# A change to a kernel

A Trainium2 kernel in Tile for eight cores. Each change is traced through the code before it is run; then its result is given, and at the end why.

## The inputs

From the reference program:

~~~python
D_MODEL = 2048
BATCH = 1
SEQ = 256
DEPTH = 1
CHUNK = 64
HEAD_DIM = 64
SWA_HEADS = (D_MODEL // 2) // HEAD_DIM
SWA_KV_HEADS = 2
SWA_GROUP = SWA_HEADS // SWA_KV_HEADS
WINDOW = 128
WINDOW_CHUNKS = WINDOW // CHUNK
BAND = WINDOW_CHUNKS * CHUNK
SB_HEADS = (D_MODEL // 2) // HEAD_DIM
SB_BLOCK = 128
NUM_BUCKETS = 32
MAX_DISTANCE = 128
W_QA = SWA_HEADS * HEAD_DIM
W_KVA = SWA_KV_HEADS * HEAD_DIM
W_SB = SB_HEADS * HEAD_DIM
MIX_WIDTH = W_QA + W_SB
IN_WIDTH = W_QA + 2 * W_KVA + 3 * W_SB
SPLITS = (W_QA, W_QA + W_KVA, W_QA + 2 * W_KVA, W_QA + 2 * W_KVA + W_SB, W_QA + 2 * W_KVA + 2 * W_SB)
D_FF = -(-8 * D_MODEL // (3 * 256)) * 256
N_MOD = 6
EPS = 1e-6
kernel_name = "hybrid_swa_sink_stickbreak_adaln_block"
_drawn_inputs = setup_float32
def setup_float32(seed: int = 0) -> dict:
    key = jax.random.key(0)
    ks = jax.random.split(key, 20)
    f32 = jnp.float32
    nrm = lambda k, shape, s: jax.random.normal(k, shape, f32) * s
    return {
        "x": nrm(ks[0], (BATCH, SEQ, D_MODEL), 1.0),
        "c": nrm(ks[1], (BATCH, D_MODEL), 1.0),
        "w_ada": nrm(ks[2], (DEPTH, D_MODEL, N_MOD * D_MODEL), 0.5 * D_MODEL ** -0.5),
        "b_ada": nrm(ks[3], (DEPTH, N_MOD * D_MODEL), 0.01),
        "g_mix": 1.0 + nrm(ks[4], (DEPTH, D_MODEL), 0.02),
        "w_in": nrm(ks[5], (DEPTH, D_MODEL, IN_WIDTH), D_MODEL ** -0.5),
        "b_in": nrm(ks[6], (DEPTH, IN_WIDTH), 0.02),
        "rel_bias": nrm(ks[7], (NUM_BUCKETS, SWA_HEADS), 0.5),
        "sinks": nrm(ks[8], (DEPTH, SWA_HEADS), 1.0),
        "g_out_a": 1.0 + nrm(ks[9], (DEPTH, W_QA), 0.02),
        "g_out_b": 1.0 + nrm(ks[10], (DEPTH, W_SB), 0.02),
        "w_o": nrm(ks[11], (DEPTH, MIX_WIDTH, D_MODEL), MIX_WIDTH ** -0.5),
        "b_o": nrm(ks[12], (DEPTH, D_MODEL), 0.02),
        "g_ffn": 1.0 + nrm(ks[13], (DEPTH, D_MODEL), 0.02),
        "w_gate": nrm(ks[14], (DEPTH, D_MODEL, D_FF), D_MODEL ** -0.5),
        "w_up": nrm(ks[15], (DEPTH, D_MODEL, D_FF), D_MODEL ** -0.5),
        "w_down": nrm(ks[16], (DEPTH, D_FF, D_MODEL), D_FF ** -0.5),
        "g_final": 1.0 + nrm(ks[17], (D_MODEL,), 0.02),
    }
def setup_float32(seed=0):
    import zlib
    import numpy as np
    out = dict(_drawn_inputs(seed))
    spreads = {}
    factors = {'b_ada': 3.798,
     'g_mix': 8.0,
     'b_in': 3.714,
     'sinks': 8.0,
     'g_out_a': 8.0,
     'g_out_b': 8.0,
     'b_o': 8.0,
     'g_ffn': 8.0,
     'g_final': 2.838}
    for name, (base, spread) in spreads.items():
        noise = np.random.default_rng([zlib.crc32(name.encode()), seed]).standard_normal(out[name].shape)
        drawn = base * np.exp(spread * noise) if base else spread * noise
        out[name] = __import__('jax').numpy.asarray(drawn.astype(out[name].dtype))
    for name, factor in factors.items():
        out[name] = (out[name] * factor).astype(out[name].dtype)
    return out
def setup_inputs():
    return {k: jnp.asarray(v).astype(jnp.bfloat16) for k, v in setup_float32(0).items()}
~~~

## The kernel

This version passes the check below.

~~~python
import math
import numpy as np
import ml_dtypes
import concourse.bass as bass
from concourse import mybir
BF = mybir.dt.bfloat16
F32 = mybir.dt.float32
F16 = mybir.dt.float16
AF = mybir.ActivationFunctionType
OP = mybir.AluOpType
AX = mybir.AxisListType
ALL = ("core_a", "core_b", "hbm")
EPS = 1e-6
def input_shard_spec():
    return {
        "x": (None, None, ALL),
        "g_mix": (None, ALL),
        "w_in": (None, ALL, None),
        "rel_bias": (None, ALL),
        "sinks": (None, ALL),
        "g_out_a": (None, ALL),
        "g_out_b": (None, ALL),
        "w_o": (None, None, ALL),
        "b_o": (None, ALL),
        "g_ffn": (None, ALL),
        "w_gate": (None, None, ALL),
        "w_up": (None, None, ALL),
        "w_down": (None, ALL, None),
        "g_final": (ALL,),
    }
def t5_bucket(rel):
    n = np.abs(rel)
    nf = np.maximum(n, 1).astype(np.float32)
    scale = np.float32(math.log(128 / 8))
    large = 8 + (np.log(nf / np.float32(8)) / scale * np.float32(8)).astype(np.int32)
    large = np.minimum(large, 15)
    return (rel > 0).astype(np.int32) * 16 + np.where(n < 8, n, large)
def build_consts():
    p = np.arange(128)
    c = {}
    c["ident"] = np.eye(128)
    c["ones"] = np.ones((128, 128))
    c["negtri"] = -(p[:, None] > p[None, :]).astype(np.float32)
    c["negones"] = -np.ones((128, 128))
    c["mneg"] = np.where(p[:, None] < p[None, :], 0.0, -30000.0)
    z = np.zeros((128, 136))
    z[p, 7 + (p % 16) * 8] = 1
    c["zsel"] = z
    c["ma"] = (p[:, None] // 8 == p[None, :] // 8).astype(np.float32)
    c["selk"] = ((p[:, None] == p[None, :] % 64) & (p[:, None] < 64)).astype(np.float32)
    rel = np.arange(320) - 191
    er = np.zeros((128, 320))
    bucket = t5_bucket(rel)
    ok = (rel >= -127) & (rel <= 127)
    er[bucket[ok], np.arange(320)[ok]] = 1
    c["er"] = er
    kp = np.arange(-64, 128)
    q = p[:, None]
    valid = np.where(q < 64, kp[None, :] < 64, kp[None, :] >= 0)
    c["smask"] = np.where(valid, 0.0, -1e30)
    off, cols = {}, 0
    for k, v in c.items():
        off[k] = (cols, v.shape[1])
        cols += v.shape[1]
    return np.concatenate([c[k] for k in c], axis=1).astype(ml_dtypes.bfloat16), off
def kernel(tc, ins, outs):
    nc = tc.nc
    G = [list(range(8))]
    cnp, coff = build_consts()
    cdram = nc.inline_tensor(cnp, name="consts")
    ET = mybir.EngineType
    from contextlib import ExitStack
    with ExitStack() as es:
        es.enter_context(tc.manual_schedule())
        sb = es.enter_context(tc.sbuf_pool(name="sb", bufs=1))
        pp = es.enter_context(tc.psum_pool(name="pp", bufs=8))
        dr = es.enter_context(tc.tile_pool(name="dr", bufs=1, space=bass.MemoryType.DRAM))
        sb4 = es.enter_context(tc.sbuf_pool(name="sb4", bufs=5))
        sbs = es.enter_context(tc.sbuf_pool(name="sbs", bufs=3))
        def T(shape, dt, name):
            return sb.tile(shape, dt, name=name)
        def TB(shape, dt, name):
            return sb4.tile(shape, dt, name=name, tag="big")
        def TS(shape, dt, name, tag):
            return sbs.tile(shape, dt, name=name, tag=tag)
        def bank(dt=F32):
            n = 512 if dt == F32 else 1024
            return pp.tile([128, n], dt, name="ps", tag="ps")
        def mm(out, lhsT, rhs, start, stop):
            nc.tensor.matmul(out, lhsT, rhs, start=start, stop=stop, skip_group_check=True)
        cst = T([128, cnp.shape[1]], BF, "cst")
        def C(name, lo=0, hi=None):
            o, n = coff[name]
            return cst[:, o + lo:o + (n if hi is None else hi)]
        ident = C("ident")
        onesb = C("ones")
        x_own = T([128, 2, 256], BF, "x_own")
        ccol = T([128, 16], BF, "ccol")
        ada1 = [TB([128, 4, 2, 256], BF, f"ada1{q}") for q in range(4)]
        sbw = es.enter_context(tc.sbuf_pool(name="sbw", bufs=1))
        w_in = sbw.tile([128, 2, 4352], BF, name="w_in", tag="wA")
        ada2 = sbw.tile([128, 16, 3, 256], BF, name="ada2", tag="wbig")
        adag = T([128, 16, 256], BF, "adag")
        w_o = T([128, 16, 256], BF, "w_o")
        rows1 = T([14, 128], BF, "rows1")
        rows2 = T([9, 128], BF, "rows2")
        vrow = T([1, 192], BF, "vrow")
        relb = T([32, 2], BF, "relb")
        sink = T([128, 2], BF, "sink")
        st1_r = T([128, 8, 2], F32, "st1_r")
        rkv = T([128, 8, 256], F16, "rkv")
        rqa = T([128, 8, 256], F16, "rqa")
        rqs = T([128, 8, 256], F16, "rqs")
        rks = T([128, 8, 256], F16, "rks")
        rvs = T([128, 8, 256], F16, "rvs")
        og = [T([128, 8, 260], BF, f"og{t}") for t in range(2)]
        yg = [T([128, 8, 260], BF, f"yg{t}") for t in range(2)]
        x1r = [T([128, 256], BF, f"x1r{t}") for t in range(2)]
        gr = T([128, 512], BF, "gr")
        rD = [r[:].bitcast(BF).rearrange("p r f -> p (r f)") for r in (rks, rvs)]
        fin = [rqa[:].bitcast(BF), rqs[:].bitcast(BF)]
        recvs = [r[:] for r in (st1_r, rkv, rqa, rqs, rks, rvs, *og, *yg, *x1r, gr)]
        NR = len(recvs)
        cc = es.enter_context(tc.collective(replica_groups=G, shared_outs=recvs, sems=NR + 9))
        sem_iter = iter(cc.sems)
        def bcast(dst, src, **kw):
            sem = next(sem_iter)
            inc = cc.remote_dma_broadcast_einops(dst, src, remote_sem=sem, **kw)
            cc.wait_inc(sem, inc, acquire=[dst])
        def gather(dst, src):
            bcast(dst, src, repeat="R p f -> S p R f")
        def gather_bits(dst, src):
            sem = next(sem_iter)
            I32 = mybir.dt.int32
            inc = cc.remote_dma_broadcast_einops(dst.bitcast(I32), src.bitcast(I32), remote_sem=sem, repeat="R p f -> S p R f")
            cc.wait_inc(sem, inc, acquire=[dst])
        def a2a_tok(dst, src, pat):
            bcast(dst, src, rearrange=pat, sizes={"S": 8})
        spid = nc.sync.partition_id()
        gpid = nc.gpsimd.partition_id()
        nc.scalar.dma_start(out=x_own[:], in_=ins["x"][0].rearrange("(t p) d -> p t d", p=128))
        nc.scalar.dma_start(out=ccol[:], in_=ins["c"][0].rearrange("(p k) -> p k", p=128))
        nc.scalar.dma_start(out=relb[:], in_=ins["rel_bias"][:, :])
        nc.scalar.dma_start(out=cst[:], in_=cdram[:, :])
        nc.scalar.preload_act_table_set("natural_log_exp_and_others")
        warm = T([128, 512], BF, "warm")
        nc.vector.memset(warm[:], 1.0)
        wps = bank()
        def warm_up(n):
            for i in range(n):
                mm(wps[:], warm[:, 0:128], warm[:], True, True)
        warm_up(8)
        qaZ = T([128, 2, 256], F16, "qaZ")
        qsZ = T([128, 2, 256], F16, "qsZ")
        nc.vector.memset(qaZ[:], 0.0)
        nc.vector.memset(qsZ[:], 0.0)
        pn = T([128, 2, 2, 256], F16, "pn")
        nc.vector.memset(pn[:, 1, :, 0:64], 0.0)
        onesf = T([128, 128], F32, "onesf")
        nc.vector.memset(onesf[:], 1.0)
        nhalf = T([128, 2], F32, "nhalf")
        nc.vector.memset(nhalf[:], -0.5)
        epsc = T([128, 1], F32, "epsc")
        nc.vector.memset(epsc[:], EPS)
        st1 = T([128, 2], F32, "st1")
        for t in range(2):
            junk = TS([128, 256], F32, f"junkx{t}", "junk")
            nc.vector.scalar_tensor_tensor(out=junk[:], in0=x_own[:, t, :], scalar=1.0, in1=x_own[:, t, :], op0=OP.mult, op1=OP.mult, accum_out=st1[:, t:t + 1])
        cact = T([128, 16], F16, "cact")
        ce = T([128, 16], F32, "ce")
        nc.scalar.activation(out=ce[:], in_=ccol[:], func=AF.Exp, scale=-1.0)
        nc.vector.tensor_scalar(ce[:], ce[:], 1.0, None, OP.add)
        nc.vector.reciprocal(out=ce[:], in_=ce[:])
        nc.vector.tensor_tensor(out=cact[:], in0=ce[:], in1=ccol[:], op=OP.mult)
        hist = []
        depth = [4]
        SYNC = mybir.DependencyInfo(mybir.DependencyClass.Sync, mybir.DependencyReason.DATA)
        def ld(out, in_):
            i = nc.sync.dma_start(out=out, in_=in_)
            if len(hist) >= depth[0]:
                tc.add_manual_dep(i.ins, hist[-depth[0]].ins.name, SYNC, reason="prefetch depth")
            hist.append(i)
        adav = ins["w_ada"][0].rearrange("(p k) (j c) -> p k j c", p=128, j=6)
        for q in range(4):
            for j in range(2):
                ld(ada1[q][:, :, j, :], adav[:, 4 * q:4 * q + 4, j, bass.ds(spid * 256, 256)])
        relB = T([32, 2, 128], BF, "relB")
        nc.vector.tensor_copy(out=relB[:], in_=relb[:].unsqueeze(2).to_broadcast([32, 2, 128]))
        trow = T([128, 320, 2], BF, "trow")
        for h in range(2):
            ps = bank()
            mm(ps[:, 0:320], relB[:, h, :], C("er")[0:32, :], True, True)
            nc.vector.tensor_copy(out=trow[:, :, h], in_=ps[:, 0:320])
        warm_up(3)
        skew = dr.tile([128 * 640], BF, name="skew")
        nc.sync.dma_start(out=skew[:].rearrange("(p f) -> p f", p=128), in_=trow[:].rearrange("p u h -> p (u h)"))
        winv = ins["w_in"][0].rearrange("(b p) c -> p b c", p=128)
        for lo, hi in ((1280, 2304), (2304, 3328), (1024, 1280), (0, 1024), (3328, 4352)):
            if hi - lo > 256:
                for b in range(2):
                    ld(w_in[:, b, lo:hi], winv[:, b, lo:hi])
            else:
                ld(w_in[:, :, lo:hi], winv[:, :, lo:hi])
            if lo == 1280:
                bsk = T([128, 192, 2], BF, "bsk")
                nc.sync.dma_start(out=bsk[:].rearrange("p k h -> p (k h)"), in_=skew[254:254 + 128 * 638].rearrange("(p f) -> p f", p=128)[:, 0:384])
        def ld_ada2(j):
            for q in range(4):
                ld(ada2[:, 4 * q:4 * q + 4, j, :], adav[:, 4 * q:4 * q + 4, 2 + j, bass.ds(spid * 256, 256)])
        def r2(ap):
            return ap.rearrange("o (b p) -> (o b) p", p=128)
        gq = nc.gpsimd
        badv = ins["b_ada"][0].rearrange("(j c) -> j c", j=6)
        gq.dma_start(out=rows1[0:2, :], in_=r2(ins["g_mix"][:, :]))
        for b in range(2):
            gq.dma_start(out=rows1[2 + 6 * b:8 + 6 * b, :], in_=badv[:, bass.ds(gpid * 256 + 128 * b, 128)])
        gather(st1_r[:], st1[:])
        kv = gpid // 4
        bq = ins["b_in"][0]
        b3 = bq[1280:4352].rearrange("(j c) -> j c", j=3)
        gq.dma_start(out=rows2[0:3, :], in_=b3[:, bass.ds(gpid * 128, 128)])
        gq.dma_start(out=rows2[3:4, :], in_=ins["b_in"][:, bass.ds(gpid * 128, 128)])
        gq.dma_start(out=rows2[4:5, 0:64], in_=ins["b_in"][:, bass.ds(kv * 64 + 1024, 64)])
        gq.dma_start(out=rows2[4:5, 64:128], in_=ins["b_in"][:, bass.ds(kv * 64 + 1024, 64)])
        gq.dma_start(out=vrow[:, 0:64], in_=ins["b_in"][:, bass.ds(kv * 64 + 1152, 64)])
        gq.dma_start(out=vrow[:, 64:192], in_=ins["b_in"][:, bass.ds(gpid * 128 + 3328, 128)])
        gq.dma_start(out=rows2[5:6, :], in_=ins["g_out_a"][:, :])
        gq.dma_start(out=rows2[6:7, :], in_=ins["g_out_b"][:, :])
        gq.dma_start(out=rows2[7:9, :], in_=r2(ins["g_ffn"][:, :]))
        gq.dma_start(out=sink[:], in_=ins["sinks"][:, :].to_broadcast([128, 2]))
        bo_bc = T([128, 256], BF, "bo_bc")
        gsend = T([128, 512], BF, "gsend")
        def late_small():
            gq.dma_start(out=bo_bc[:], in_=ins["b_o"][:, :].to_broadcast([128, 256]))
            gq.dma_start(out=gsend[:, 256:512], in_=ins["g_final"][:].unsqueeze(0).to_broadcast([128, 256]))
        def cast(src, dt, name):
            t = T([128, 128], dt, name)
            nc.vector.tensor_copy(out=t[:], in_=src)
            return t
        ident16 = cast(ident, F16, "ident16")
        negtri16 = cast(C("negtri"), F16, "negtri16")
        negones16 = cast(C("negones"), F16, "negones16")
        identf = cast(ident, F32, "identf")
        maf = cast(C("ma"), F32, "maf")
        def rstd_of(ssq, n, name, w):
            ms = T([128, w], F32, name + "_ms")
            r = T([128, w], F32, name + "_r")
            nc.vector.tensor_scalar(ms[:], ssq, 1.0 / n, EPS, OP.mult, OP.add)
            nc.gpsimd.tensor_tensor(out=r[:], in0=ms[:], in1=nhalf[:, 0:w], op=OP.pow)
            return r
        def rstd_act(ssq, n, name, w):
            r = T([128, w], F32, name + "_r")
            nc.scalar.activation(out=r[:], in_=ssq, func=AF.Ln, scale=1.0 / n, bias=epsc[:, 0:1])
            nc.scalar.activation(out=r[:], in_=r[:], func=AF.Exp, scale=-0.5)
            return r
        def bcast_cols(r, w, name):
            d = TS([128, w, 128], F32, name + "_d", "junk")
            for i in range(w):
                nc.vector.tensor_scalar(d[:, i, :], identf[:], r[:, i:i + 1], None, OP.mult)
            ps = bank()
            mm(ps[:, 0:128 * w], onesf[:], d[:].rearrange("p w f -> p (w f)"), True, True)
            o = T([128, w, 128], F32, name + "_b")
            nc.scalar.copy(out=o[:].rearrange("p w f -> p (w f)"), in_=ps[:, 0:128 * w])
            return o
        ssx = T([128, 2], F32, "ssx")
        nc.vector.tensor_reduce(out=ssx[:], in_=st1_r[:].rearrange("p r s -> p s r"), axis=AX.X, op=OP.add)
        rx = rstd_act(ssx[:], 2048, "rx", 2)
        xn = T([128, 2, 256], F16, "xn")
        for t in range(2):
            nc.vector.tensor_scalar(xn[:, t, :], x_own[:, t, :], rx[:, t:t + 1], None, OP.mult)
        mp1 = bank()
        def mod1(q, j):
            for b in range(2):
                for k in range(4 * q, 4 * q + 4):
                    mm(mp1[:, 2 * j + b:2 * j + b + 1], ada1[q][:, k - 4 * q, j, 128 * b:128 * b + 128], cact[:, k:k + 1], q == 0 and j == 0 and b == 0 and k == 0, k == 15)
        for q in range(2):
            for j in range(2):
                mod1(q, j)
                warm_up(1)
        xnp = bank(F16)
        for t in range(2):
            for b in range(2):
                nc.tensor.transpose(xnp[:, b * 256 + t * 128:b * 256 + t * 128 + 128], xn[:, t, b * 128:b * 128 + 128], ident16[:])
        c1p = bank(BF)
        nc.tensor.transpose(c1p[:, 0:14], rows1[:], ident[0:14, 0:14])
        cv1 = T([128, 14], F32, "cv1")
        nc.vector.tensor_copy(out=cv1[:], in_=c1p[:, 0:14])
        for q in range(2, 4):
            for j in range(2):
                mod1(q, j)
                warm_up(1 if q + j < 4 else 4)
        sh1 = T([128, 2], F32, "sh1")
        A1 = T([128, 2], F32, "A1")
        bad = cv1[:, 2:14].rearrange("p (b j) -> p j b", j=6)
        nc.vector.tensor_tensor(out=sh1[:], in0=mp1[:, 0:2], in1=bad[:, 0, :], op=OP.add)
        nc.vector.tensor_tensor(out=A1[:], in0=mp1[:, 2:4], in1=bad[:, 1, :], op=OP.add)
        nc.vector.scalar_tensor_tensor(out=A1[:], in0=A1[:], scalar=1.0, in1=cv1[:, 0:2], op0=OP.add, op1=OP.mult)
        hT = T([128, 2, 256], F16, "hT")
        for b in range(2):
            nc.vector.tensor_scalar(hT[:, b, :], xnp[:, b * 256:b * 256 + 256], A1[:, b:b + 1], sh1[:, b:b + 1], OP.mult, OP.add)
        bm = T([128, 2, 192], BF, "bm")
        for h in range(2):
            nc.gpsimd.tensor_tensor(out=bm[:, h, :], in0=bsk[:, :, h], in1=C("smask"), op=OP.add)
        ev = [0]
        def evac(out, in_):
            ev[0] += 1
            if ev[0] % 2 == 1:
                return nc.vector.tensor_copy(out=out, in_=in_)
            return nc.scalar.copy(out=out, in_=in_)
        PROJ = {"qa": 0, "qs": 1280, "ks": 2304, "vs": 3328}
        PDST = {"qa": rqa, "qs": rqs, "ks": rks, "vs": rvs}
        stile = {}
        def proj(nm, parts=range(4)):
            base = PROJ[nm]
            if nm not in stile:
                stile[nm] = TB([128, 8, 256], F16, "s" + nm)
            s = stile[nm]
            for i in parts:
                ps = bank()
                for u in range(2):
                    for b in range(2):
                        c0 = base + 128 * (2 * i + u)
                        mm(ps[:, 256 * u:256 * u + 256], w_in[:, b, c0:c0 + 128], hT[:, b, :], u == 0 and b == 0, b == 1)
                last = evac(s[:, 2 * i:2 * i + 2, :].rearrange("p s f -> p (s f)"), ps[:])
            if i == 3:
                bcast(PDST[nm][:], s[:], rearrange="R p S f -> S p R f")
            return last
        proj("qs")
        proj("ks")
        skv = TB([128, 8, 256], F16, "skv")
        kvs = T([128, 2, 256], F16, "kvs")
        wkv = T([128, 2, 2, 128], BF, "wkv")
        for j in range(2):
            nc.vector.tensor_copy(out=wkv[:, :, :, 64 * j:64 * j + 64], in_=w_in[:, :, 1024 + 128 * j:1152 + 128 * j].rearrange("p b (h c) -> p b h c", h=2))
        ps = bank()
        for h in range(2):
            for b in range(2):
                mm(ps[:, 256 * h:256 * h + 256], wkv[:, b, h, :], hT[:, b, :], h == 0 and b == 0, b == 1)
        evac(kvs[:, 0, :], ps[:, 0:256])
        evac(kvs[:, 1, :], ps[:, 256:512])
        for h in range(2):
            nc.vector.tensor_copy(out=skv[:, 4 * h:4 * h + 4, :], in_=kvs[:, h, :].unsqueeze(1).to_broadcast([128, 4, 256]))
        bcast(rkv[:], skv[:], rearrange="R p S f -> S p R f")
        proj("qa")
        gate_ins = proj("vs")
        late_small()
        c2p = bank(BF)
        nc.tensor.transpose(c2p[:, 0:9], rows2[:], ident[0:9, 0:9])
        cv2 = T([128, 9], F32, "cv2")
        nc.vector.tensor_copy(out=cv2[:], in_=c2p[:, 0:9])
        q8 = T([128, 2], F32, "q8")
        for i in range(2):
            nc.vector.tensor_scalar(q8[:, i:i + 1], cv2[:, 3 * i:3 * i + 1], 0.125, None, OP.mult)
        def mod_mm(src):
            ps = bank()
            for b in range(2):
                for k in range(16):
                    mm(ps[:, b:b + 1], src[:, k, 128 * b:128 * b + 128], cact[:, k:k + 1], b == 0 and k == 0, k == 15)
            return ps
        def mod_add(ps, j, name):
            o = T([128, 2], F32, name)
            nc.vector.tensor_tensor(out=o[:], in0=ps[:, 0:2], in1=bad[:, j, :], op=OP.add)
            return o
        def mod_col(src, j, name):
            return mod_add(mod_mm(src), j, name)
        def mod_rows(src, j, name, out):
            ps = mod_mm(src)
            yield
            col = mod_add(ps, j, name + "_c")
            d = TS([128, 2, 128], F32, name + "_d", "junk")
            for b in range(2):
                nc.gpsimd.tensor_scalar(d[:, b, :], identf[:], col[:, b:b + 1], None, OP.mult)
            yield
            ps = bank()
            mm(ps[:, 0:256], onesf[:], d[:].rearrange("p w f -> p (w f)"), True, True)
            nc.scalar.copy(out=out, in_=ps[:, 0:256])
            yield
        def psum_sum(lhsT, r, ps):
            for R in range(8):
                mm(ps[:, 0:256], lhsT, r[:, R, :], R == 0, R == 7)
        def zero_padded_q(dst, r, col):
            ps = bank()
            psum_sum(ident, r, ps)
            nc.vector.tensor_scalar(dst[0:64, 0, :], ps[0:64, 0:256], cv2[0:64, col:col + 1], 0.125, OP.add, OP.mult)
            nc.scalar.activation(out=dst[64:128, 1, :], in_=ps[64:128, 0:256], func=AF.Identity, bias=q8[64:128, col // 3:col // 3 + 1], scale=0.125)
        depth[0] = 3
        after_vs = len(hist)
        ld_ada2(0)
        tc.add_manual_dep(hist[after_vs].ins, gate_ins.ins.name, SYNC, reason="exchanges first")
        wov = ins["w_o"][0].rearrange("(k p) c -> p k c", p=128)
        for q in range(4):
            ld(w_o[:, 4 * q:4 * q + 4, :], wov[:, 4 * q:4 * q + 4, :])
        zero_padded_q(qsZ, rqs, 0)
        ps = bank()
        psum_sum(ident, rks, ps)
        ksT = T([128, 256], F16, "ksT")
        nc.vector.tensor_scalar(ksT[:], ps[:, 0:256], cv2[:, 1:2], None, OP.add)
        ps = bank()
        psum_sum(C("selk"), rkv, ps)
        kkT = T([128, 256], F16, "kkT")
        nc.scalar.activation(out=kkT[:], in_=ps[:, 0:256], func=AF.Identity, bias=cv2[:, 4:5])
        az, zs, ls, sp = [], [], [], []
        def logits(t):
            nb = t + 1
            z = bank()
            for h in range(2):
                for kb in range(nb):
                    o = (h * nb + kb) * 128
                    mm(z[:, o:o + 128], ksT[:, 128 * kb:128 * kb + 128], qsZ[:, h, 128 * t:128 * t + 128], h == 0 and kb == 0, kb < t)
                    if kb == t:
                        mm(z[:, o:o + 128], ident, C("mneg"), False, True)
            az.append(T([128, 256 * nb], F32, f"az{t}"))
            zs.append(z)
        def log_abs(t):
            e, z, n = az[t], zs[t], 256 * (t + 1)
            nc.scalar.activation(out=e[:], in_=z[:, 0:n], func=AF.Abs)
        def log_soft(t):
            e = az[t]
            nc.scalar.activation(out=e[:], in_=e[:], func=AF.Exp, scale=-1.0)
            nc.scalar.activation(out=e[:], in_=e[:], func=AF.Ln, bias=1.0)
        def softplus(t):
            n = 256 * (t + 1)
            w = T([128, n], F16, f"sp{t}")
            nc.vector.scalar_tensor_tensor(out=w[:], in0=zs[t][:, 0:n], scalar=0.0, in1=az[t][:], op0=OP.max, op1=OP.add)
            u = T([128, n], F16, f"ls{t}")
            nc.vector.scalar_tensor_tensor(out=u[:], in0=zs[t][:, 0:n], scalar=0.0, in1=az[t][:], op0=OP.min, op1=OP.subtract)
            sp.append(w)
            ls.append(u)
        logits(0)
        log_abs(0)
        log_soft(0)
        zero_padded_q(qaZ, rqa, 3)
        softplus(0)
        logits(1)
        log_abs(1)
        at = [None, None]
        def stick(t):
            nb = t + 1
            n = 256 * nb
            spv = sp[t][:].rearrange("p (h b f) -> p h b f", h=2, b=nb)
            ps = bank()
            mm(ps[:, 0:n], ident16[:], ls[t][:], True, False)
            for h in range(2):
                for kb in range(nb):
                    o = (h * nb + kb) * 128
                    mm(ps[:, o:o + 128], negtri16[:], spv[:, h, kb, :], False, kb == t)
                    if kb < t:
                        mm(ps[:, o:o + 128], negones16[:], spv[:, h, t, :], False, True)
            a = T([128, n], F16, f"a{t}")
            nc.scalar.activation(out=a[:], in_=ps[:, 0:n], func=AF.Exp)
            at[t] = a[:].rearrange("p (h b f) -> p h b f", h=2, b=nb)
        negsink = T([128, 2], F32, "negsink")
        nc.vector.tensor_scalar(negsink[:], sink[:], -1.0, None, OP.mult)
        sinkf = T([128, 2], F32, "sinkf")
        nc.vector.tensor_copy(out=sinkf[:], in_=sink[:])
        soft = [None, None]
        WIN = ((128, 0, 64), (192, 64, 0))
        lps = [None, None]
        def win_logits(t):
            nk, k0, c0 = WIN[t]
            lp = lps[t] = bank()
            for h in range(2):
                o = lp[:, 256 * h:256 * h + nk]
                mm(o, qaZ[:, h, 128 * t:128 * t + 128], kkT[:, k0:k0 + nk], h == 0, False)
            for h in range(2):
                mm(lp[:, 256 * h:256 * h + nk], ident, bm[:, h, c0:192], False, True)
        def win_soft(t):
            nk, k0, c0 = WIN[t]
            lv = lps[t][:].rearrange("p (h k) -> p h k", h=2)[:, :, 0:nk]
            mx = T([128, 2], F32, f"mx{t}")
            nc.vector.tensor_reduce(out=mx[:], in_=lv, axis=AX.X, op=OP.max)
            yield
            nm = T([128, 2], F32, f"nm{t}")
            nc.vector.scalar_tensor_tensor(out=nm[:], in0=mx[:], scalar=-1.0, in1=negsink[:], op0=OP.mult, op1=OP.min)
            den = T([128, 2], F32, f"den{t}")
            es_ = T([128, 2], F32, f"es{t}")
            pf = T([128, 2, 192], F16, f"pf{t}")
            for h in range(2):
                nc.scalar.activation(out=pf[:, h, 0:nk], in_=lv[:, h, :], func=AF.Exp, bias=nm[:, h:h + 1], accum_out=den[:, h:h + 1])
            sd = T([128, 2], F32, f"sd{t}")
            nc.vector.tensor_tensor(out=sd[:], in0=sinkf[:], in1=nm[:], op=OP.add)
            nc.scalar.activation(out=es_[:], in_=sd[:], func=AF.Exp)
            soft[t] = (den, es_, pf)
            yield
        def normalize(t):
            nk, k0, c0 = WIN[t]
            den, es_, pf = soft[t]
            rd = T([128, 2], F32, f"rd{t}")
            nc.vector.tensor_tensor(out=rd[:], in0=den[:], in1=es_[:], op=OP.add)
            nc.vector.reciprocal(out=rd[:], in_=rd[:])
            nc.vector.tensor_scalar(pn[:, t, 0, k0:k0 + nk], pf[:, 0, 0:nk], rd[:, 0:1], None, OP.mult)
            nc.vector.tensor_scalar(pn[:, t, 1, k0:k0 + nk], pf[:, 1, 0:nk], rd[:, 1:2], None, OP.mult)
        vps = [None, None]
        vv = [None, None]
        def v_sum(tt):
            ps = vps[tt] = bank()
            for R in range(8):
                mm(ps[:, 0:64], rkv[:, R, 128 * tt:128 * tt + 128], ident[:, 64:128], R == 0, False)
            for R in range(8):
                mm(ps[:, 64:192], rvs[:, R, 128 * tt:128 * tt + 128], ident, False, False)
            mm(ps[:, 0:192], onesb[0:1, :], vrow[:], False, True)
        def v_copy(tt):
            vv[tt] = T([128, 192], F16, f"vv{tt}")
            nc.vector.tensor_copy(out=vv[tt][:], in_=vps[tt][:, 0:192])
        win_logits(0)
        for _ in win_soft(0):
            pass
        stick(0)
        win_logits(1)
        v_sum(0)
        v_sum(1)
        v_copy(0)
        normalize(0)
        log_soft(1)
        osend = [T([128, 260], BF, f"osend{t}") for t in range(2)]
        sqs = {}
        gout = T([128, 2, 128], F32, "gout")
        for w in range(2):
            nc.gpsimd.tensor_copy(out=gout[:, w, :], in_=cv2[:, 5 + w:6 + w].to_broadcast([128, 128]))
        def probs_t(t):
            nb = t + 1
            tp = bank(F16)
            for h in range(2):
                for kb in range(nb):
                    o = (h * nb + kb) * 128
                    nc.tensor.transpose(tp[:, o:o + 128], pn[:, t, h, 128 * kb:128 * kb + 128], ident16[:])
            pT = T([128, 2, nb, 128], F16, f"pT{t}")
            nc.vector.tensor_copy(out=pT[:].rearrange("p h b f -> p (h b f)"), in_=tp[:, 0:256 * nb])
            return pT
        vsl = lambda kb, h: vv[kb][:, 64 + 64 * h:128 + 64 * h]
        val = lambda kb, h: vv[kb][:, 0:64]
        def attn_v(t, w1, w0):
            nb = t + 1
            ps = bank()
            for which, v, w in ((1, vsl, w1), (0, val, w0)):
                o = 128 * which
                for h in range(2):
                    for kb in range(nb):
                        mm(ps[64 * h:64 * h + 64, o:o + 128], v(kb, h), w[:, h, kb, :], which == 1 and kb == 0, kb == nb - 1)
            sq = sqs[t] = T([128, 256], BF, f"sq{t}")
            nc.scalar.activation(out=sq[:], in_=ps[:, 0:256], func=AF.Square)
            nc.vector.tensor_tensor(out=osend[t][:, 0:256], in0=ps[:, 0:256], in1=gout[:].rearrange("p w f -> p (w f)"), op=OP.mult)
        def o_send(t):
            stp = lps[t][:, 510:512]
            for w in (1, 0):
                mm(stp[:, w:w + 1], sqs[t][:, 128 * w:128 * w + 128], onesb[:, 0:1], False, True)
            i = nc.vector.tensor_copy(out=osend[t][:, 256:260].bitcast(F32), in_=stp)
            gather_bits(og[t][:], osend[t][:])
            return i
        gt1 = T([128, 256], F16, "gt1")
        pT0 = probs_t(0)
        soft1 = win_soft(1)
        next(soft1)
        attn_v(0, at[0], pT0)
        send0 = o_send(0)
        next(soft1)
        gt1_fill = mod_rows(ada2[:, :, 0, :], 2, "gt1", gt1[:])
        next(gt1_fill)
        warm_up(2)
        softplus(1)
        next(gt1_fill)
        stick(1)
        warm_up(2)
        normalize(1)
        v_copy(1)
        pT1 = probs_t(1)
        attn_v(1, at[1], pT1)
        o_send(1)
        next(gt1_fill)
        gated = len(hist)
        ld_ada2(2)
        tc.add_manual_dep(hist[gated + 1].ins, send0.ins.name, SYNC, reason="exchanges first")
        ld_ada2(1)
        gv = ins["w_gate"][0].rearrange("(k p) c -> p k c", p=128)
        uv = ins["w_up"][0].rearrange("(k p) c -> p k c", p=128)
        wgu = []
        depth[0] = 4
        for c, (lo, n, tag, kq) in enumerate(((0, 256, "wA", 4), (256, 448, "wB", 2))):
            wc = sbw.tile([128, 16, 2 * n], BF, name=f"wgu{c}", tag=tag)
            for q in range(16 // kq):
                for v, o in ((gv, 0), (uv, n)):
                    ld(wc[:, kq * q:kq * q + kq, o:o + n], v[:, kq * q:kq * q + kq, lo:lo + n])
            wgu.append(wc)
        wrem = sbw.tile([128, 16, 128], BF, name="wrem", tag="wrem")
        def wgu_block(k, j, g):
            if j < 2:
                return wgu[0][:, k, 256 * g + 128 * j:256 * g + 128 * j + 128]
            if j < 5:
                return wgu[1][:, k, 448 * g + 128 * (j - 2):448 * g + 128 * (j - 2) + 128]
            return wrem[:, k, :]
        wd = sbw.tile([128, 6, 2048], BF, name="wd", tag="wbig")
        dv = ins["w_down"][0]
        depth[0] = 4
        for j in range(6):
            if j == 3:
                for q in range(4):
                    ld(adag[:, 4 * q:4 * q + 4, :], adav[:, 4 * q:4 * q + 4, 5, bass.ds(spid * 256, 256)])
            P = 128 if j < 5 else 64
            for u in range(2):
                ld(wd[0:P, j, 1024 * u:1024 * u + 1024], dv[128 * j:128 * j + P, 1024 * u:1024 * u + 1024])
        xb = TB([128, 2, 256], F16, "xb")
        gbo = T([128, 256], F32, "gbo")
        nc.gpsimd.tensor_tensor(out=gbo[:], in0=gt1[:], in1=bo_bc[:], op=OP.mult)
        for t in range(2):
            nc.gpsimd.tensor_tensor(out=xb[:, t, :], in0=gbo[:], in1=x_own[:, t, :], op=OP.add)
        ysend = [T([128, 260], BF, f"ysend{t}") for t in range(2)]
        for b in range(2):
            nc.gpsimd.memset(ysend[0][:, 129 * b + 128:129 * b + 129], 0.0)
        x1t, wps_o = [], []
        def wo_mm(t):
            wp = bank()
            for w in range(2):
                for R in range(8):
                    mm(wp[:, 256 * w:256 * w + 256], og[t][:, R, 128 * w:128 * w + 128], w_o[:, 8 * w + R, :], w == 0 and R == 0, R == 7)
            wps_o.append(wp)
        ros = []
        def wo_stats(t):
            so = T([128, 2], F32, f"so{t}")
            nc.vector.tensor_reduce(out=so[:], in_=og[t][:, :, 256:260].bitcast(F32).rearrange("p r s -> p s r"), axis=AX.X, op=OP.add)
            ros.append(rstd_act(so[:], 1024, f"ro{t}", 2))
        def wo_evac(t):
            wp, ro = wps_o[t], ros[t]
            ta = TS([128, 256], F16, f"ta{t}", "junk")
            nc.scalar.mul(out=ta[:], in_=wp[:, 0:256], mul=ro[:, 0:1])
            nc.vector.scalar_tensor_tensor(out=ta[:], in0=wp[:, 256:512], scalar=ro[:, 1:2], in1=ta[:], op0=OP.mult, op1=OP.add)
            nc.vector.tensor_tensor(out=ta[:], in0=ta[:], in1=gt1[:], op=OP.mult)
            x1 = T([128, 256], BF, f"x1_{t}")
            nc.vector.tensor_tensor(out=x1[:], in0=ta[:], in1=xb[:, t, :], op=OP.add)
            jk = TS([128, 256], F32, f"jq{t}", "junk")
            nc.scalar.activation(out=jk[:], in_=x1[:], func=AF.Square, accum_out=ysend[t][:, 258:260].bitcast(F32))
            x1t.append(x1)
        def y_send(t):
            x1 = x1t[t]
            tp = bank(BF)
            for b in range(2):
                nc.tensor.transpose(tp[:, 128 * b:128 * b + 128], x1[:, 128 * b:128 * b + 128], ident)
            nc.vector.tensor_scalar(ysend[t][:, 0:128], tp[:, 0:128], A2[:, 0:1], None, OP.mult)
            nc.vector.tensor_scalar(ysend[t][:, 129:257], tp[:, 128:256], A2[:, 1:2], None, OP.mult)
            gather_bits(yg[t][:], ysend[t][:])
        wo_mm(0)
        wo_stats(0)
        a2p = mod_mm(ada2[:, :, 2, :])
        wo_mm(1)
        wo_evac(0)
        A2 = mod_add(a2p, 4, "A2")
        nc.vector.scalar_tensor_tensor(out=A2[:], in0=A2[:], scalar=1.0, in1=cv2[:, 7:9], op0=OP.add, op1=OP.mult)
        wo_stats(1)
        y_send(0)
        warm_up(3)
        sh2p = mod_mm(ada2[:, :, 1, :])
        warm_up(2)
        wo_evac(1)
        sh2 = mod_add(sh2p, 3, "sh2")
        for b in range(2):
            nc.gpsimd.tensor_copy(out=ysend[1][:, 129 * b + 128:129 * b + 129], in_=sh2[:, b:b + 1])
        y_send(1)
        warm_up(4)
        nc.scalar.preload_act_table_set("silu_and_others")
        for t in range(2):
            a2a_tok(x1r[t][:], x1t[t][:], "R (S a) f -> S (a R) f")
        bias = T([128, 6, 2], F32, "bias")
        fT = [T([128, 6, 128], BF, f"fT{t}") for t in range(2)]
        for t in range(2):
            nc.gpsimd.memset(fT[t][64:128, 5, :], 0.0)
        gub = {}
        def gu_mm(t, j, ks):
            w = 128 + t
            if (t, j) not in gub:
                gub[t, j] = bank()
            ps = gub[t, j]
            for g in range(2 if j < 5 else 1):
                for k in ks:
                    mm(ps[:, 256 * g:256 * g + w], wgu_block(k, j, g), yg[t][:, k // 2, 129 * (k % 2):129 * (k % 2) + w], g == 0 and k == 0, k == 15)
        def token_scale(t):
            sy = T([128, 1], F32, f"sy{t}")
            nc.vector.tensor_reduce(out=sy[:], in_=yg[t][:, :, 258:260].bitcast(F32).rearrange("p r s -> p s r"), axis=AX.X, op=OP.add)
            return bcast_cols(rstd_of(sy[:], 2048, f"rf{t}", 1), 1, f"rs{t}")[:, 0, :]
        pend = []
        def gu_flush(n):
            while len(pend) > n:
                t, j, P, gu = pend.pop(0)
                nc.vector.scalar_tensor_tensor(out=fT[t][0:P, j, :], in0=gu[0:P, 1, :], scalar=bias[0:P, j, 1:2], in1=gu[0:P, 0, :], op0=OP.add, op1=OP.mult)
        def gu_evac(t, j):
            ps = gub[t, j]
            if t == 1:
                if j < 5:
                    nc.scalar.copy(out=bias[:, j, :], in_=ps[:].rearrange("p (g f) -> p g f", g=2)[:, :, 128])
                else:
                    nc.scalar.copy(out=bias[:, j, 0:1], in_=ps[:, 128:129])
                    nc.scalar.copy(out=bias[0:64, j, 1:2], in_=ps[64:128, 128:129])
            r = rs[t]
            gu = TS([128, 2, 128], F32, f"gu{t}{j}", "gu")
            if j < 5:
                P = 128
                nc.vector.tensor_tensor(out=gu[:], in0=ps[:].rearrange("p (g f) -> p g f", g=2)[:, :, 0:128], in1=r.unsqueeze(1).to_broadcast([128, 2, 128]), op=OP.mult)
            else:
                P = 64
                nc.vector.tensor_tensor(out=gu[0:64, 0, :], in0=ps[0:64, 0:128], in1=r[0:64, :], op=OP.mult)
                nc.vector.tensor_tensor(out=gu[0:64, 1, :], in0=ps[64:128, 0:128], in1=r[64:128, :], op=OP.mult)
            nc.scalar.activation(out=gu[0:P, 0, :], in_=gu[0:P, 0, :], func=AF.Silu, bias=bias[0:P, j, 0:1])
            pend.append((t, j, P, gu))
            gu_flush(1)
        rs = [None, None]
        for q in range(4):
            for j in (0, 1):
                gu_mm(0, j, range(4 * q, 4 * q + 4))
        rs[0] = token_scale(0)
        for j in (0, 1):
            gu_mm(1, j, range(0, 8))
            if j == 0:
                rs[1] = token_scale(1)
            gu_mm(1, j, range(8, 16))
            for t in (1, 0):
                gu_evac(t, j)
        for q in range(8):
            for g in range(2):
                nc.gpsimd.tensor_copy(out=wrem[:, 2 * q:2 * q + 2, 64 * g:64 * g + 64], in_=wgu[1][:, 2 * q:2 * q + 2, 448 * g + 384:448 * g + 448])
        nc.gpsimd.memset(wd[64:128, 5, :], 0.0)
        for q in range(6):
            for t in range(2):
                for j in range(2, 6):
                    gu_mm(t, j, (2 * q, 2 * q + 1))
        gt2_fill = mod_rows(adag, 5, "gt2", gsend[:, 0:256])
        for t in (1, 0):
            for j in range(2, 6):
                gu_mm(t, j, range(12, 16))
                gu_evac(t, j)
            if t == 1:
                next(gt2_fill)
        gu_flush(0)
        next(gt2_fill)
        nc.scalar.preload_act_table_set("natural_log_exp_and_others")
        pD = {t: TB([128, 2048], BF, f"pD{t}") for t in (1, 0)}
        def down(t, n, pieces, mid=None):
            ps = bank()
            for j in range(6):
                mm(ps[:], fT[t][:, j, :], wd[:, j, 512 * n:512 * n + 512], j == 0, j == 5)
                if mid and j == 2:
                    mid()
            for u in range(pieces):
                w = 512 // pieces
                evac(pD[t][:, 512 * n + w * u:512 * n + w * u + w], ps[:, w * u:w * u + w])
        def d_send(t, lo, hi):
            c = slice(512 * lo, 512 * hi)
            a2a_tok(rD[t][:, c], pD[t][:, c], "R (S a) f -> S (R a) f")
        def d_sum(t):
            ps = bank()
            for o in range(8):
                mm(ps[:, 0:256], C("zsel", 7 - o, 135 - o), rD[t][:, 256 * o:256 * o + 256], o == 0, o == 7)
            x2 = T([128, 256], F32, f"x2_{t}")
            nc.vector.tensor_tensor(out=x2[:], in0=ps[:, 0:256], in1=gr[:, 0:256], op=OP.mult)
            nc.vector.tensor_tensor(out=x2[:], in0=x2[:], in1=x1r[t][:], op=OP.add)
            jk = TS([128, 256], F32, f"jk{t}", "junk")
            s2 = T([128, 1], F32, f"s2_{t}")
            nc.vector.scalar_tensor_tensor(out=jk[:], in0=x2[:], scalar=1.0, in1=x2[:], op0=OP.mult, op1=OP.mult, accum_out=s2[:])
            return x2, s2
        def d_rstd(t, s2):
            ps = bank()
            mm(ps[:, 0:1], maf[:], s2[:], True, True)
            return rstd_act(ps[:, 0:1], 2048, f"r2_{t}", 1)
        def d_out(t, x2, r, parts):
            fo = T([128, 256], BF, f"fo{t}")
            nc.vector.scalar_tensor_tensor(out=fo[:], in0=x2[:], scalar=r[:, 0:1], in1=gr[:, 256:512], op0=OP.mult, op1=OP.mult)
            w = 128 // parts
            for u in range(parts):
                p = slice(w * u, w * u + w)
                gather(fin[t][p], fo[p])
            for u in range(parts):
                p = slice(w * u, w * u + w)
                (nc.sync, nc.scalar)[u].dma_start(
                    out=outs[0][0][128 * t:128 * t + 128, :].rearrange("(S a) (o f) -> (a o) S f", S=8, o=8)[p],
                    in_=fin[t][p],
                )
        for n in range(4):
            down(1, n, 2 if n == 3 else 1)
            if n == 0:
                next(gt2_fill)
                a2a_tok(gr[:], gsend[:], "R (S a) f -> S (a R) f")
            if n:
                d_send(1, 0 if n == 1 else n, n + 1)
        one = {}
        def sum_one():
            one["x2"], one["s2"] = d_sum(1)
        def rstd_one():
            one["r"] = d_rstd(1, one["s2"])
        down(0, 0, 1)
        down(0, 1, 1, sum_one)
        d_send(0, 0, 2)
        down(0, 2, 1, rstd_one)
        d_out(1, one["x2"], one["r"], 1)
        d_send(0, 2, 3)
        down(0, 3, 2)
        d_send(0, 3, 4)
        x2, s2 = d_sum(0)
        d_out(0, x2, d_rstd(0, s2), 2)
~~~

## The check

Each version is built for the chip and then run in the instruction-level simulator with its race detector on. The run must end, and the outputs must be finite and agree with the reference within bounds. A version can fail by a data race, a semaphore race, a deadlock, NaN or inf, wrong values, a read of memory that it has not written, or a refusal by the build. The simulator fills memory that was never written with NaN and refuses most reads of bytes that still belong to an earlier tile. Tile gives a tile its slot at its first write; tiles of one tag take their slots in the order in which the code first writes them, while other ready work may be reordered; a deadlock over slots is found when the kernel is built.

## Change 1, to the kernel above

~~~diff
--- before.py
+++ after.py
@@ -116,12 +116,13 @@
         og = [T([128, 8, 260], BF, f"og{t}") for t in range(2)]
         yg = [T([128, 8, 260], BF, f"yg{t}") for t in range(2)]
         x1r = [T([128, 256], BF, f"x1r{t}") for t in range(2)]
-        gr = T([128, 512], BF, "gr")
+        gr = T([128, 256], BF, "gr")
+        gt2a = T([128, 8, 256], BF, "gt2a")
         rD = [r[:].bitcast(BF).rearrange("p r f -> p (r f)") for r in (rks, rvs)]
         fin = [rqa[:].bitcast(BF), rqs[:].bitcast(BF)]
-        recvs = [r[:] for r in (st1_r, rkv, rqa, rqs, rks, rvs, *og, *yg, *x1r, gr)]
+        recvs = [r[:] for r in (st1_r, rkv, rqa, rqs, rks, rvs, *og, *yg, *x1r, gr, gt2a)]
         NR = len(recvs)
-        cc = es.enter_context(tc.collective(replica_groups=G, shared_outs=recvs, sems=NR + 9))
+        cc = es.enter_context(tc.collective(replica_groups=G, shared_outs=recvs, sems=NR + 12))
         sem_iter = iter(cc.sems)
         def bcast(dst, src, **kw):
             sem = next(sem_iter)
@@ -229,10 +230,11 @@
         gq.dma_start(out=rows2[7:9, :], in_=r2(ins["g_ffn"][:, :]))
         gq.dma_start(out=sink[:], in_=ins["sinks"][:, :].to_broadcast([128, 2]))
         bo_bc = T([128, 256], BF, "bo_bc")
-        gsend = T([128, 512], BF, "gsend")
+        gsend = T([128, 256], BF, "gsend")
+        gt2 = T([128, 256], BF, "gt2")
         def late_small():
             gq.dma_start(out=bo_bc[:], in_=ins["b_o"][:, :].to_broadcast([128, 256]))
-            gq.dma_start(out=gsend[:, 256:512], in_=ins["g_final"][:].unsqueeze(0).to_broadcast([128, 256]))
+            gq.dma_start(out=gsend[:], in_=ins["g_final"][:].unsqueeze(0).to_broadcast([128, 256]))
         def cast(src, dt, name):
             t = T([128, 128], dt, name)
             nc.vector.tensor_copy(out=t[:], in_=src)
@@ -351,11 +353,13 @@
         q8 = T([128, 2], F32, "q8")
         for i in range(2):
             nc.vector.tensor_scalar(q8[:, i:i + 1], cv2[:, 3 * i:3 * i + 1], 0.125, None, OP.mult)
-        def mod_mm(src):
-            ps = bank()
+        def mod_mm(src, ps=None):
+            first = ps is None
+            if first:
+                ps = bank()
             for b in range(2):
                 for k in range(16):
-                    mm(ps[:, b:b + 1], src[:, k, 128 * b:128 * b + 128], cact[:, k:k + 1], b == 0 and k == 0, k == 15)
+                    mm(ps[:, b:b + 1], src[:, k, 128 * b:128 * b + 128], cact[:, k:k + 1], first and b == 0 and k == 0, k == 15)
             return ps
         def mod_add(ps, j, name):
             o = T([128, 2], F32, name)
@@ -363,8 +367,8 @@
             return o
         def mod_col(src, j, name):
             return mod_add(mod_mm(src), j, name)
-        def mod_rows(src, j, name, out):
-            ps = mod_mm(src)
+        def mod_rows(src, j, name, out, acc=None):
+            ps = mod_mm(src, acc)
             yield
             col = mod_add(ps, j, name + "_c")
             d = TS([128, 2, 128], F32, name + "_d", "junk")
@@ -591,12 +595,11 @@
         wd = sbw.tile([128, 6, 2048], BF, name="wd", tag="wbig")
         dv = ins["w_down"][0]
         depth[0] = 4
-        for j in range(6):
-            if j == 3:
-                for q in range(4):
-                    ld(adag[:, 4 * q:4 * q + 4, :], adav[:, 4 * q:4 * q + 4, 5, bass.ds(spid * 256, 256)])
-            P = 128 if j < 5 else 64
-            for u in range(2):
+        for q in range(4):
+            ld(adag[:, 4 * q:4 * q + 4, :], adav[:, 4 * q:4 * q + 4, 5, bass.ds(spid * 256, 256)])
+        for u in range(2):
+            for j in range(6):
+                P = 128 if j < 5 else 64
                 ld(wd[0:P, j, 1024 * u:1024 * u + 1024], dv[128 * j:128 * j + P, 1024 * u:1024 * u + 1024])
         xb = TB([128, 2, 256], F16, "xb")
         gbo = T([128, 256], F32, "gbo")
@@ -658,6 +661,7 @@
         nc.scalar.preload_act_table_set("silu_and_others")
         for t in range(2):
             a2a_tok(x1r[t][:], x1t[t][:], "R (S a) f -> S (a R) f")
+        a2a_tok(gr[:], gsend[:], "R (S a) f -> S (a R) f")
         bias = T([128, 6, 2], F32, "bias")
         fT = [T([128, 6, 128], BF, f"fT{t}") for t in range(2)]
         for t in range(2):
@@ -717,65 +721,65 @@
                 nc.gpsimd.tensor_copy(out=wrem[:, 2 * q:2 * q + 2, 64 * g:64 * g + 64], in_=wgu[1][:, 2 * q:2 * q + 2, 448 * g + 384:448 * g + 448])
         nc.gpsimd.memset(wd[64:128, 5, :], 0.0)
         for q in range(6):
-            for t in range(2):
+            for t in (1, 0):
                 for j in range(2, 6):
                     gu_mm(t, j, (2 * q, 2 * q + 1))
-        gt2_fill = mod_rows(adag, 5, "gt2", gsend[:, 0:256])
+        gt2_fill = mod_rows(adag, 5, "gt2", gt2[:], gub[0, 5][:, 384:386])
+        next(gt2_fill)
+        next(gt2_fill)
         for t in (1, 0):
             for j in range(2, 6):
                 gu_mm(t, j, range(12, 16))
                 gu_evac(t, j)
-            if t == 1:
-                next(gt2_fill)
+                if t == 1 and j == 5:
+                    next(gt2_fill)
+                    gather(gt2a[:], gt2[:])
         gu_flush(0)
-        next(gt2_fill)
         nc.scalar.preload_act_table_set("natural_log_exp_and_others")
         pD = {t: TB([128, 2048], BF, f"pD{t}") for t in (1, 0)}
         def down(t, n, pieces, mid=None):
-            ps = bank()
-            for j in range(6):
-                mm(ps[:], fT[t][:, j, :], wd[:, j, 512 * n:512 * n + 512], j == 0, j == 5)
-                if mid and j == 2:
-                    mid()
+            w = 512 // pieces
             for u in range(pieces):
-                w = 512 // pieces
-                evac(pD[t][:, 512 * n + w * u:512 * n + w * u + w], ps[:, w * u:w * u + w])
+                c = slice(512 * n + w * u, 512 * n + w * u + w)
+                ps = bank()
+                for j in range(6):
+                    mm(ps[:, 0:w], fT[t][:, j, :], wd[:, j, c], j == 0, j == 5)
+                    if mid and j == 1:
+                        mid()
+                nc.vector.tensor_tensor(out=pD[t][:, c], in0=ps[:, 0:w], in1=gt2a[:].rearrange("p r f -> p (r f)")[:, c], op=OP.mult)
         def d_send(t, lo, hi):
             c = slice(512 * lo, 512 * hi)
             a2a_tok(rD[t][:, c], pD[t][:, c], "R (S a) f -> S (R a) f")
         def d_sum(t):
             ps = bank()
+            mm(ps[:, 0:256], ident, x1r[t][:], True, False)
             for o in range(8):
-                mm(ps[:, 0:256], C("zsel", 7 - o, 135 - o), rD[t][:, 256 * o:256 * o + 256], o == 0, o == 7)
-            x2 = T([128, 256], F32, f"x2_{t}")
-            nc.vector.tensor_tensor(out=x2[:], in0=ps[:, 0:256], in1=gr[:, 0:256], op=OP.mult)
-            nc.vector.tensor_tensor(out=x2[:], in0=x2[:], in1=x1r[t][:], op=OP.add)
+                mm(ps[:, 0:256], C("zsel", 7 - o, 135 - o), rD[t][:, 256 * o:256 * o + 256], False, o == 7)
             jk = TS([128, 256], F32, f"jk{t}", "junk")
             s2 = T([128, 1], F32, f"s2_{t}")
-            nc.vector.scalar_tensor_tensor(out=jk[:], in0=x2[:], scalar=1.0, in1=x2[:], op0=OP.mult, op1=OP.mult, accum_out=s2[:])
-            return x2, s2
+            nc.scalar.activation(out=jk[:], in_=ps[:, 0:256], func=AF.Square, accum_out=s2[:])
+            return ps[:, 0:256], s2
         def d_rstd(t, s2):
             ps = bank()
             mm(ps[:, 0:1], maf[:], s2[:], True, True)
             return rstd_act(ps[:, 0:1], 2048, f"r2_{t}", 1)
         def d_out(t, x2, r, parts):
             fo = T([128, 256], BF, f"fo{t}")
-            nc.vector.scalar_tensor_tensor(out=fo[:], in0=x2[:], scalar=r[:, 0:1], in1=gr[:, 256:512], op0=OP.mult, op1=OP.mult)
+            nc.vector.scalar_tensor_tensor(out=fo[:], in0=x2, scalar=r[:, 0:1], in1=gr[:], op0=OP.mult, op1=OP.mult)
             w = 128 // parts
             for u in range(parts):
                 p = slice(w * u, w * u + w)
                 gather(fin[t][p], fo[p])
             for u in range(parts):
                 p = slice(w * u, w * u + w)
-                (nc.sync, nc.scalar)[u].dma_start(
+                (nc.sync, nc.scalar)[u % 2].dma_start(
                     out=outs[0][0][128 * t:128 * t + 128, :].rearrange("(S a) (o f) -> (a o) S f", S=8, o=8)[p],
                     in_=fin[t][p],
                 )
         for n in range(4):
             down(1, n, 2 if n == 3 else 1)
             if n == 0:
-                next(gt2_fill)
-                a2a_tok(gr[:], gsend[:], "R (S a) f -> S (a R) f")
+                pass
             if n:
                 d_send(1, 0 if n == 1 else n, n + 1)
         one = {}
@@ -792,4 +796,4 @@
         down(0, 3, 2)
         d_send(0, 3, 4)
         x2, s2 = d_sum(0)
-        d_out(0, x2, d_rstd(0, s2), 2)
+        d_out(0, x2, d_rstd(0, s2), 4)
~~~

### Trace

1. The hunks, in order.
 - Receive tiles: `gr` shrinks to [128,256], `gt2a` [128,8,256] is new and joins `recvs`, and the count becomes `sems=NR + 12`.
 - `gsend` shrinks to 256 columns and holds only g_final. `gt2` [128,256] is new.
 - `mod_mm` and `mod_rows` take an optional PSUM view, and with one given the first matmul has start False.
 - Loads: `adag` now precedes all of `wd`, whose loop becomes u outer, j inner.
 - The `gr` exchange moves up behind `x1r`.
 - The gate/up loop visits t as (1, 0). `gt2_fill` uses `gub[0, 5][:, 384:386]` and `gt2a` is gathered.
 - `down` takes one bank per piece and multiplies by `gt2a`.
 - `d_sum` adds x1 on the tensor engine and returns PSUM. `d_out` reads that PSUM.
 - The last `d_out` has four parts.

2. Semaphores. Is `next(sem_iter)` ever exhausted? Calls: st1 1; qs, ks, kv, qa, vs 5; og 2; yg 2; x1r 2; gr 1; gt2a 1; `d_send(1)` at n=1,2,3 gives 3; `d_send(0)` 3; `d_out(1)` 1; `d_out(0)` 4. The sum is 25. NR is 6+2+2+2+1+1 = 14, so 26 exist. The old code had 13+9 = 22 for 22 calls, so one semaphore is now spare. Each exchange draws its own, so no wait can be met by another exchange's increments. What the builder does with a spare is not printed; nothing waits on it.

3. SBUF space. Growth per partition: `gt2a` +4096, `gt2` +512, `gr` −512, `gsend` −512, the two removed `x2_` tiles −2048, net +1536 bytes. The new total follows.
 - Pool `sb`: about 103,700 before, mostly the 20,480 of the five f16 receives, 16,640 of og and yg, 16,384 of adag and w_o, plus about 300 of columns; 105,500 after.
 - `sb4`: 5×4096 = 20,480. `sbs`: two tags, 3×1024 each, 6,144.
 - `sbw`: 17,408 + 24,576 + 28,672 + 4,096 = 74,752.
 - Sum near 206,900. The Trainium skill's SBUF page gives about 208 KiB usable, 212,992 bytes. Padding some forty column tiles to 32 bytes adds roughly 1,300. It fits with over 4 KiB left.

4. The borrowed PSUM columns. Do columns 384 and 385 of `gub[0, 5]` hold stale written-bits when `first and b == 0 and k == 0` is False? For j=5 `for g in range(2 if j < 5 else 1)` runs g=0 only, and with t=0 w is 128, so only columns 0:128 are written. The first of those, at q=0, k=0, has start True. The PSUM page says such a matmul clears the bits of the whole 2 KiB bank on the quadrants written; `wrem[:, k, :]` has 128 columns, so all four. At `mod_mm`, column 384 is clear: k=0 overwrites, k=1..15 add. Column 385 likewise for b=1. The later `gu_mm(0, 5, range(12, 16))` has start False and continues columns 0:128 intact. The values are right.

5. Engines on that bank. `mod_add` reads 384:386 on the vector engine while the tensor engine returns to columns 0:128 of the same bank. Both touch one Tile tensor, and same-bank accesses by two engines within a tensor are serialized. Does this form a cycle? `mod_add` needs only `mod_mm`, which needs `adag`; it stands in vector order before every `gu_evac` of j=2..5. The chain runs forward only.

6. Slots of "ps". The q loop first writes `gub[1,2..5]`, then `gub[0,2..5]`: eight banks, all live. `mod_mm` takes no ninth, which would have had nothing freed yet. The third `next(gt2_fill)` calls `bank()` after t=1, j=5, when the four t=1 banks have been evacuated, and those were first written earliest. `wps` was last used by `warm_up(4)` before this. No deadlock over slots.

7. `gt2_fill` pacing. `mod_rows` has three yields and gets three `next` calls. The diagonal `d` (tag "junk") is first written at the second, read at the third; gu tiles use tag "gu" in between. The gpsimd scaling reads `identf` and `col`, both SBUF, which is legal. `gt2` is filled by `nc.scalar.copy` before `gather(gt2a[:], gt2[:])`, so the send reads written bytes.

8. Loads. `adag` has its own tile, and every read of it is in `mod_mm`. `wd` shares "wbig" with `ada2`, whose last read is `sh2p`; that read depends on no load behind wd. Every (j, u) pair still loads: 6×2 pieces, with rows 64:128 of j=5 covered by `nc.gpsimd.memset(wd[64:128, 5, :], 0.0)`. Complete.

9. Exchange of `gr`. `gsend` is filled in `late_small`, long before. Rows of `gr` are (a R), and every row of `gsend` on core R is the same g_final slice, so row a*8+R carries the slice of feature block R, matching `x1r`. Nothing else touches `gr` earlier.

10. `down`. Does `gt2a` index match pD columns? The gather is "R p f -> S p R f", so `gt2a` flattened is R*256+f, the global feature; pD column 512n+i is the same feature. Gating each core's partial equals gating the sum, apart from bf16 rounding of a similar relative size. n=0 uses columns 0:512, blocks 0 and 1; n=3, pieces=2 uses 1536:1792 and 1792:2048, one block each. The operands are one PSUM input and one SBUF input. `mid` is passed only with pieces=1, so `sum_one` and `rstd_one` run once each.

11. `d_sum`. `ident` with `x1r[t]` has start True, then eight zsel matmuls with start False, the last with stop. For o, zsel places row p at o+(p%16)*8, thus (a o), the same row order as `x1r`. The sum is x1 plus the gated partials in fp32. Square reads PSUM and writes `jk` and `s2`. `natural_log_exp_and_others` is preloaded, and Square already runs under it in `wo_evac`.

12. `d_out`. The vector instruction has x2 as its only PSUM tensor input; `r[:, 0:1]` and `gr[:]` are in SBUF. The bank of x2 stays live across `down(0, 2, ...)` and `d_rstd`: one held bank among eight.

13. Four parts. Slices 0:32, 32:64, 64:96, 96:128; queue index u % 2 stays in the two-entry tuple. Each slice has its own semaphore and acquire, and its own output rows.

14. Can a remote write overtake a local read in the aliased receives? `rD` reuses rks and rvs, `fin` reuses rqa and rqs. Any sender's pD still depends on `yg` from all cores, and each core's yg follows its reads of those four tiles through og. `gt2a` is fresh memory with no earlier local access. Closed.

15. Weighing. No step leaves a fault. The riskiest new access is the accumulation into `gub[0, 5][:, 384:386]` without start, closed by the start matmul of `gu_mm(0, 5, ...)` at k=0, which cleared that bank. The remaining uncertainty is the spare semaphore and the tight SBUF. The forecast is that the version passes.

Verdict before the run: it passes the check (chance of passing: 90 in 100).

### Result

The version passed the check.

## Why change 1 passed

A near version deadlocked:

~~~text
concourse.bass_interp.DeadlockException: Deadlock detected!
Tile ps_1359 (needed by I-1360, InstMatmult from kernel.py::90) is waiting for a slot of tag 'ps' (without tag= or offset=, a tile's tag is its name) of pool 'pp' (bufs=8); all of that tag's slots are held by ps_1183, ps_1188, ps_1193, ps_1198, ps_1201, ps_1206, ps_1211, ps_1216.
If the tiles on a line above must be live at the same time, raise bufs= for their tag or give some of them another tag.
Core 0, ins I-1361, InstMatmult from kernel.py::90 deadlocked waiting for instruction I-1360, InstMatmult from kernel.py::90 to start in instruction I-1361
[cut]
~~~

From that version to this one:

~~~diff
--- before.py
+++ after.py
@@ -354,9 +354,11 @@
         for i in range(2):
             nc.vector.tensor_scalar(q8[:, i:i + 1], cv2[:, 3 * i:3 * i + 1], 0.125, None, OP.mult)
-        def mod_mm(src):
-            ps = bank()
+        def mod_mm(src, ps=None):
+            first = ps is None
+            if first:
+                ps = bank()
             for b in range(2):
                 for k in range(16):
-                    mm(ps[:, b:b + 1], src[:, k, 128 * b:128 * b + 128], cact[:, k:k + 1], b == 0 and k == 0, k == 15)
+                    mm(ps[:, b:b + 1], src[:, k, 128 * b:128 * b + 128], cact[:, k:k + 1], first and b == 0 and k == 0, k == 15)
             return ps
         def mod_add(ps, j, name):
@@ -366,6 +368,6 @@
         def mod_col(src, j, name):
             return mod_add(mod_mm(src), j, name)
-        def mod_rows(src, j, name, out):
-            ps = mod_mm(src)
+        def mod_rows(src, j, name, out, acc=None):
+            ps = mod_mm(src, acc)
             yield
             col = mod_add(ps, j, name + "_c")
@@ -720,8 +722,8 @@
         nc.gpsimd.memset(wd[64:128, 5, :], 0.0)
         for q in range(6):
-            for t in range(2):
+            for t in (1, 0):
                 for j in range(2, 6):
                     gu_mm(t, j, (2 * q, 2 * q + 1))
-        gt2_fill = mod_rows(adag, 5, "gt2", gt2[:])
+        gt2_fill = mod_rows(adag, 5, "gt2", gt2[:], gub[0, 5][:, 384:386])
         next(gt2_fill)
         next(gt2_fill)
~~~

The easiest place to break was the "ps" tag, `bufs=8`. The q loop opens eight banks, `gub[t, j]` for two t and j = 2..5. None is evacuated until its `gu_mm(t, j, range(12, 16))` has run.

In the near version `mod_mm` always called `bank()`, and the early `next(gt2_fill)` put its matmuls ahead of those last ones. The message shows this: ps_1359, needed by I-1360, finds all eight slots held, and I-1361 waits behind I-1360. The ids fit too: eight tiles and 6 × 28 = 168 matmuls make 176, and 1183 + 176 = 1359.

The passing version hands over `gub[0, 5][:, 384:386]`, so no ninth bank is asked for before the evacuations. `first` is then False. The values hold because `gu_mm(0, 5, ...)` started that bank at k = 0 and writes only columns 0:128. The Trainium skill's PSUM page says a start clears the bits of the whole 2 KiB bank on the written quadrants; the two columns are overwritten at k = 0 and added to afterwards.

In the kernel before the change the first `next(gt2_fill)` came after the t = 1 evacuations, so slots were free. The deciding rule is the slot count, from the code and the message. The swap to `for t in (1, 0)` alone was not run.

On a chip. No chip run of this version is shown, and a pass in the simulator leaves that open.

The trace in hindsight. The forecast was right. Step 6 decided it: that a ninth bank "would have had nothing freed yet" is what the near version's message confirms. Step 4 closed the values of the borrowed columns, and step 5 the bank shared by two engines.

Step 3 stands too. Its 103,700 needs the "about 300 of columns" added: recounted without padding, pool `sb` held 103,960 bytes before, and the net of 1,536 makes 105,496, so "105,500 after" and the sum near 206,900 hold. The semaphore recount of 25 calls against 26 stands.

The pass settles both open doubts: the spare semaphore and the SBUF space did no harm. Step 2 left the builder's handling of the spare open, since it is not printed.

To carry over. When work that takes a PSUM slot moves ahead of the evacuations, count the banks of that tag still open at its first write; if it borrows columns of an open bank instead, check that an earlier start cleared that bank and that no later start there clears it again.
